# A change to a kernel

A Trainium2 kernel in Tile. Each change is traced through the code before it is run; then its result is given, and at the end why.

## The inputs

From the reference program:

~~~python
D_MODEL = 1024
BATCH = 1
SEQ = 128
DEPTH = 2
DEC_BATCH = 1
DEC_SEQ = 512
PAST_LEN = 128
GRID_W = 64
D_MIX = D_MODEL
A_HEADS = 4
A_QK = 64
A_V = 2 * A_QK
A_WIDTH = A_HEADS * A_V
B_HEADS = 4
B_DK = 64
B_DV = 64
B_WIDTH = B_HEADS * B_DV
B_QKV = B_HEADS * (2 * B_DK + B_DV)
C_HEADS = 4
C_DK = 64
C_DV = 64
C_KEYS = C_HEADS * C_DK
C_WIDTH = C_HEADS * C_DV
SHORT_CONV = 3
DELTA_CHUNK = 64
HGRN_CHUNK = 16
Q_BLOCK = 128
ROPE_BASE = 10000.0
D_FF = ((8 * D_MODEL // 3 + 255) // 256) * 256
ALPHA = (2 * DEPTH) ** 0.25
BETA_INIT = (8 * DEPTH) ** -0.25
LN_EPS = 1e-5
RMS_EPS = 1e-6
IN_SPLITS = (A_HEADS * 2 * A_QK, A_HEADS * 2 * A_QK, A_WIDTH,
             B_QKV, B_WIDTH, 2 * B_HEADS, 2 * B_HEADS,
             C_KEYS, 2 * C_KEYS, C_WIDTH, C_WIDTH)
D_IN = sum(IN_SPLITS)
kernel_name = 'hybrid_diff_delta_hgrn2_dit_step'
~~~

The reference program's inputs, by name, type and shape:

~~~text
x_prompt: float32 [1, 128, 1024]
x_sample: float32 [1, 512, 1024]
cache_attn_k: float32 [1, 2, 128, 4, 128]
cache_attn_v: float32 [1, 2, 128, 4, 128]
state_delta: float32 [1, 2, 2, 4, 64, 64]
state_hgrn: float32 [1, 2, 2, 4, 64, 64]
c: float32 [1, 1024]
c_ctx: float32 [1024]
w_mod: float32 [2, 1024, 6144]
b_mod: float32 [2, 6144]
w_in: float32 [2, 1024, 3856]
conv_w: float32 [2, 3, 768]
delta_a_log: float32 [2, 2, 4]
delta_dt_bias: float32 [2, 2, 4]
delta_norm: float32 [2, 64]
hgrn_lb: float32 [2, 2, 256]
hgrn_norm: float32 [2, 64]
diff_lambda: float32 [2, 4, 64]
diff_norm: float32 [2, 128]
w_out: float32 [2, 1024, 1024]
ln_g: float32 [2, 2, 1024]
ln_b: float32 [2, 2, 1024]
w_ffn_in: float32 [2, 1024, 5632]
w_ffn_out: float32 [2, 2816, 1024]
~~~

## The kernel

This version passes the check below. Parts that the changes do not touch are left out, as marked.

~~~python
import math
from contextlib import ExitStack
import numpy as np
import concourse.bass as bass
import concourse.tile as tile
from concourse import mybir
from concourse._compat import with_exitstack
F32 = mybir.dt.float32
F32R = mybir.dt.float32r
U8 = mybir.dt.uint8
AF = mybir.ActivationFunctionType
ALU = mybir.AluOpType
AX = mybir.AxisListType
PSUM = bass.MemoryType.PSUM
DRAM = bass.MemoryType.DRAM
P = 128
D = 1024
DEPTH = 2
NLAT = 512
NPRO = 128
NTOK = NLAT + NPRO
NT = NTOK // P
LT = NLAT // P
KT = D // P
DIN = 3856
DFF = 2816
NFF = DFF // P
AH = 4
ALPHA = (2 * DEPTH) ** 0.25
LN_EPS = 1e-5
RMS_EPS = 1e-6
GRID_W = 64
C_AQ, C_AK, C_AV, C_BQKV, C_BG, C_CQ, C_CF, C_CI = 0, 512, 1024, 1536, 2304, 2576, 2832, 3344
NB = 272
FF_PARTS = ((0, 8), (8, 16), (16, 22))
_CONST = {}
def _const_arrays():
    if _CONST:
        return _CONST["f"], _CONST["m"], _CONST["o"]
    r = np.arange(P)[:, None]
    t = np.arange(P)[None, :]
    same = (r // 64) == (t // 64)
    rc = r % 64
    tc = np.arange(64)[None, :]
    parts = {
        "ident": r == t,
# ... lines 47 to 67 left out
    d = np.arange(P) % 64
    pos = np.where((d < half)[:, None], (tok // GRID_W)[None, :], (tok % GRID_W)[None, :]).astype(np.float32)
    ang = pos * inv_freq[d % nf][:, None]
    sgn = np.where((d % half) < nf, -1.0, 1.0).astype(np.float32)[:, None]
    parts["cos"] = np.cos(ang)
    parts["sin"] = np.sin(ang) * sgn
    offs, cols, n = {}, [], 0
    for k, a in parts.items():
        a = np.ascontiguousarray(np.broadcast_to(a, (P, a.shape[1])).astype(np.float32))
        offs[k] = (n, n + a.shape[1])
        n += a.shape[1]
        cols.append(a)
    m = [((rc // (2 * b)) == (tc // (2 * b))) & ((rc // b) != (tc // b)) for b in (1, 2, 4, 8, 16, 32)]
    _CONST["f"] = np.concatenate(cols, 1)
# ... lines 82 to 92 left out
):
# ... lines 94 to 96 left out
    cp = ctx.enter_context(tc.tile_pool(name="cp", bufs=1, side="left"))
    praw = ctx.enter_context(tc.tile_pool(name="praw", bufs=3, side="left"))
    phl = ctx.enter_context(tc.tile_pool(name="phl", bufs=4, side="left"))
    dr = ctx.enter_context(tc.tile_pool(name="dr", bufs=1, space=DRAM))
    PS = {}
    def psum_phase(name, tags, alias):
        if PS:
            PS["cm"].__exit__(None, None, None)
            PS.clear()
        PS["cm"] = tc.tile_pool(name=f"ps_{name}", bufs=1, space=PSUM, reuse_waits="tile")
        PS["pool"] = PS["cm"].__enter__()
        PS["tags"] = tags
        PS["alias"] = alias
    def psB(cls, name):
        t = PS["alias"].get(cls, cls)
        banks, bufs = PS["tags"][t]
        assert banks == 2
        return PS["pool"].tile([P, 2, 512], F32, tag=f"ps_{t}", bufs=bufs, name=name)
    def psS(cls, name):
        t = PS["alias"].get(cls, cls)
        banks, bufs = PS["tags"][t]
        if banks == 2:
            return psB(cls, name)[:, 0, :]
        return PS["pool"].tile([P, 512], F32, tag=f"ps_{t}", bufs=bufs, name=name)
    psum_phase("init", {"B": (2, 2), "S": (1, 4)}, {"t": "B", "m": "S", "x": "S"})
    V, A, G, S = nc.vector, nc.scalar, nc.gpsimd, nc.sync
    def mm(out, lhsT, rhs, start=True, stop=True):
        nc.tensor.matmul(out, lhsT, rhs, start=start, stop=stop)
    def tt(eng, out, a, b, op):
        eng.tensor_tensor(out, a, b, op)
    def bc(ap, axis, n):
        a = ap.unsqueeze(axis)
        sh = list(a.shape)
        sh[axis] = n
        return a.to_broadcast(sh)
    loaded = {}
    def load_consts(pool, first, last):
        names = list(offs)
        names = names[names.index(first):names.index(last) + 1]
        a, b = offs[first][0], offs[last][1]
        t = pool.tile([P, b - a], F32, tag=f"c_{first}", name=f"c_{first}")
        S.dma_start(t, constf[:, a:b])
        for n in names:
            loaded[n] = t[:, offs[n][0] - a:offs[n][1] - a]
    def K(name):
        return loaded[name]
    load_consts(cp, "ident", "identc")
    hmask = cp.tile([P, 6 * 64], U8, name="hmask")
    hmf = cp.tile([P, 6 * 64], F32, tag="dl", name="hmf")
# ... lines 146 to 148 left out
    NR = 2 * 18 + 8 + 16
    prow = cp.tile([NR, P], F32, name="prow")
    for l in range(DEPTH):
        S.dma_start(prow[18 * l:18 * l + 18, :], conv_w[l].rearrange("t (b p) -> (t b) p", p=P))
    S.dma_start(prow[36:44, :], hgrn_lb.rearrange("d l (b p) -> (d l b) p", p=P))
    S.dma_start(prow[44:52, :], c.rearrange("o (k p) -> (o k) p", p=P))
    S.dma_start(prow[52:60, :], c_ctx.rearrange("(k p) -> k p", p=P))
    pcol = cp.tile([P, NR], F32, name="pcol")
    ps0 = psS("x", "ps_par")
    nc.tensor.transpose(ps0[:, :NR], prow, ident[:NR, :NR])
    V.tensor_copy(pcol, ps0[:, :NR])
    convc = pcol[:, 0:36].rearrange("p (l t b) -> p l t b", l=2, t=3)
    cm = cp.tile([P, KT, 32], F32, name="cm")
# ... lines 162 to 165 left out
    lbm = cp.tile([P, 2, 2], F32, name="lbm")
    lbe = cp.tile([P, 2, DEPTH, 2], F32, name="lbe")
    lbs = cp.tile([P, 2, 2], F32, name="lbs")
# ... lines 169 to 176 left out
    lbv = cp.tile([P, DEPTH, 2, 2], F32, name="lbv")
    lbi = cp.tile([P, DEPTH, 2, 2], F32, name="lbi")
    G.memset(lbv[:, 0], 0.0)
    for l in range(1, DEPTH):
        tt(V, lbv[:, l], lbe[:, :, 0, :], lbe[:, :, l, :], ALU.add)
        tt(V, lbv[:, l], lbv[:, l], lbe[:, :, 0, :], ALU.subtract)
    V.tensor_scalar(lbi, lbv, -1.0, 1.0, ALU.mult, ALU.add)
    nhalf = cp.tile([P, 8], F32, name="nhalf")
    G.memset(nhalf, -0.5)
    prm = []
    for l in range(DEPTH):
        d = {}
        lam_init = 0.8 - 0.6 * math.exp(-0.3 * l)
        dl = cp.tile([P, 2, 2, 64], F32, tag="dl", name=f"dl{l}")
        S.dma_start(dl.rearrange("p a b d -> p (a b d)"),
                    diff_lambda[l].rearrange("f d -> (f d)").partition_broadcast(P))
        pr = cp.tile([P, 2, 64], F32, tag="dlp", name=f"dlp{l}")
        tt(V, pr, dl[:, :, 0, :], dl[:, :, 1, :], ALU.mult)
        sm = cp.tile([P, 2], F32, tag="dls", name=f"dls{l}")
        V.tensor_reduce(sm, pr, axis=AX.X, op=ALU.add)
        A.activation(sm, sm, AF.Exp)
        d["nlam"] = cp.tile([P, 1], F32, name=f"nlam{l}")
        tt(V, d["nlam"], sm[:, 1:2], sm[:, 0:1], ALU.subtract)
        V.tensor_scalar_add(d["nlam"], d["nlam"], -lam_init)
        d["dn"] = cp.tile([P, P], F32, name=f"dn{l}")
        S.dma_start(d["dn"], diff_norm[l].partition_broadcast(P))
        V.tensor_scalar_mul(d["dn"], d["dn"], 1.0 - lam_init)
        for nm, src in (("bn", delta_norm), ("cn", hgrn_norm)):
            d[nm] = cp.tile([P, 64], F32, name=f"{nm}{l}")
            S.dma_start(d[nm], src[l].partition_broadcast(P))
        ga = cp.tile([P, 2, 2, 4], F32, tag="ga", name=f"ga{l}")
# ... lines 208 to 211 left out
        d["ea"] = cp.tile([P, 2, 2, 2], F32, name=f"ea{l}")
        d["dt"] = cp.tile([P, 2, 2, 2], F32, name=f"dt{l}")
# ... lines 214 to 216 left out
        V.tensor_scalar_mul(d["ea"], d["ea"], -1.0)
        prm.append(d)
    modrow = [dr.tile([2, 6 * D], F32, name=f"modrow{l}") for l in range(DEPTH)]
    xs1 = [dr.tile([NTOK, D], F32, name=f"xs_{l}") for l in range(DEPTH)]
    xs2 = [dr.tile([NTOK, D], F32, name=f"xf_{l}") for l in range(DEPTH - 1)]
    osc = [dr.tile([NTOK, D], F32, name=f"osc{l}") for l in range(DEPTH)]
    gsc = [dr.tile([NTOK, 512], F32, name=f"gsc{l}") for l in range(DEPTH)]
    vsc = [dr.tile([NTOK, 512], F32, name=f"vsc{l}") for l in range(DEPTH)]
    cqs = [dr.tile([256, NTOK], F32, name=f"cqs{l}") for l in range(DEPTH)]
    cfs = [dr.tile([512, NTOK], F32, name=f"cfs{l}") for l in range(DEPTH)]
    cis = [dr.tile([NTOK, 256], F32, name=f"cis{l}") for l in range(DEPTH)]
    qksc = [dr.tile([2, AH, P, NTOK], F32, name=f"qksc{l}") for l in range(DEPTH)]
    def xin(l, tau):
        if l > 0:
            return xs2[l - 1][tau * P:(tau + 1) * P, :]
        return x_sample[0, tau * P:(tau + 1) * P, :] if tau < LT else x_prompt[0]
    WB = [3]
    def raw_unit(src, kt, n):
        raw = praw.tile([P, 1024], F32, tag="raw", name="raw")
        rv = raw[:, :kt * n].rearrange("p (k n) -> p k n", k=kt)
        S.dma_start(rv, src)
        return raw, rv
    def unit(src, kt, n):
        raw, _ = raw_unit(src, kt, n)
        hl = phl.tile([P, 2, 1024], F32R, tag="hl", name="hl")
        A.copy(hl[:, 0, :kt * n], raw[:, :kt * n])
        tt(V, hl[:, 1, :kt * n], raw[:, :kt * n], hl[:, 0, :kt * n].bitcast(F32), ALU.subtract)
        return hl[:, :, :kt * n].rearrange("p x (k n) -> p x k n", k=kt)
    PASSES = ((0, 0), (0, 1), (1, 0))
    def gemm_T(u, xT, name):
        out = []
        for h in range(2):
            ps = psS("g", f"{name}_{h}")
            for k in range(KT):
                for i, (wi, xi) in enumerate(PASSES):
                    mm(ps[:, :320], u[:, wi, k, :], xT[:, xi, k, h * 320:(h + 1) * 320],
                       start=(k == 0 and i == 0), stop=(k == KT - 1 and i == 2))
            out.append(ps[:, :320])
        return out
    def gemm_N(ps, n, aT, tau, units, first=True, last=True):
        tot = sum(len(ks) for _, ks in units)
        j = 0
        for u, ks in units:
            for i, k in enumerate(ks):
                for q, (wi, xi) in enumerate(PASSES):
                    mm(ps[:, :n], aT[:, xi, k, tau * P:(tau + 1) * P], u[:, wi, i, :],
                       start=(first and j == 0 and q == 0), stop=(last and j == tot - 1 and q == 2))
                j += 1
    def colunit(w, c0, n=P):
        return unit(w[:, c0:c0 + n].rearrange("(k p) n -> p k n", p=P), KT, n)
    def rowunit(w, k0, nk, c0, n):
        return unit(w[k0 * P:(k0 + nk) * P, c0:c0 + n].rearrange("(k p) n -> p k n", p=P), nk, n)
    def modulation(l, chunks, pool, mtag=("ms", 2), btag=("bm", 2)):
        for j in chunks:
            ps = psS("m", f"psm{l}_{j}")
            for u in range(4):
                _, rv = raw_unit(w_mod[l][u * 256:(u + 1) * 256, j * 512:(j + 1) * 512]
                                 .rearrange("(k p) n -> p k n", p=P), 2, 512)
                for i in range(2):
                    k = 2 * u + i
                    g = 32 * (k % 4)
                    mm(ps[g:g + 32, :], cm[:, k, :], rv[:, i, :], start=(k < 4), stop=(k >= 4))
            ms = pool.tile([P, 512], F32, tag=mtag[0], bufs=mtag[1], name=f"ms{l}_{j}")
            A.copy(ms, ps)
            bm = pool.tile([2, 512], F32, tag=btag[0], bufs=btag[1], name=f"bm{l}_{j}")
            S.dma_start(bm, b_mod[l][j * 512:(j + 1) * 512].partition_broadcast(2))
            ps2 = psS("m", f"psn{l}_{j}")
            mm(ps2[:2, :], K("sel"), ms)
            tt(V, bm, ps2[:2, :], bm, ALU.add)
            S.dma_start(modrow[l][:, j * 512:(j + 1) * 512], bm)
            yield
    def rowload(pool, src, tag):
        t = pool.tile([P, D], F32, tag=tag, bufs=1, name=tag)
        S.dma_start(t, src.partition_broadcast(P))
        return t
    def modvec(l, i, j):
        return modrow[l][j, i * D:(i + 1) * D]
    def to_T(src, xT, tau, name):
        ps = psB("t", name)
        pv = ps.rearrange("p a (b t) -> p (a b) t", t=P)
        for k in range(KT):
            nc.tensor.transpose(pv[:, k, :], src[:, k * P:(k + 1) * P], ident)
        hi = xT[:, 0, :, tau * P:(tau + 1) * P]
        A.copy(hi, pv)
        tt(V, xT[:, 1, :, tau * P:(tau + 1) * P], pv, hi.bitcast(F32), ALU.subtract)
    def affine_rows(pool, l, si, mi, gsrc, bsrc):
        out = []
        for j in range(2):
            sc = rowload(pool, modvec(l, si, j), f"sc{j}")
            sh = rowload(pool, modvec(l, mi, j), f"sh{j}")
            V.tensor_scalar_add(sc, sc, 1.0)
            out.append([sc, sh])
        if gsrc is not None:
            for sc, sh in out:
                tmp = pool.tile([P, D], F32, tag="w4", bufs=WB[0], name="aft")
                tt(G, tmp, sc, bsrc, ALU.mult)
                tt(G, sh, sh, tmp, ALU.add)
                tt(G, sc, sc, gsrc, ALU.mult)
        return out
    def ln_finish(pool, r, st, g, b, dst, rows, xT, tau, name):
        mv = pool.tile([P, 2], F32, tag="mv", bufs=2, name=f"mv{name}")
        V.bn_aggr(mv, st)
        rs = pool.tile([P, 2], F32, tag="rs", bufs=2, name=f"rs{name}")
        V.tensor_scalar_add(rs[:, 0:1], mv[:, 1:2], LN_EPS)
        tt(G, rs[:, 0:1], rs[:, 0:1], nhalf[:, 0:1], ALU.pow)
        V.tensor_scalar(r, r, mv[:, 0:1], rs[:, 0:1], ALU.subtract, ALU.mult)
        if rows is not None:
            xm = pool.tile([P, D], F32, tag="w4", bufs=WB[0], name=f"xm{name}")
            tt(V, xm, r, rows[0], ALU.mult)
            tt(V, xm, xm, rows[1], ALU.add)
            to_T(xm, xT, tau, f"pt{name}")
        xo = pool.tile([P, D], F32, tag="w4", bufs=WB[0], name=f"xo{name}")
        tt(G, xo, r, g, ALU.mult)
        tt(G, xo, xo, b, ALU.add)
        S.dma_start(dst, xo)
    def pipelined(gens, width):
        todo, live = list(gens), []
        while todo or live:
            while todo and len(live) < width:
                live.append(todo.pop(0))
            for g in list(live):
                if next(g, 0) == 0:
                    live.remove(g)
                yield
    def hgrn_local(l, taus, hp, st, hqm):
        X = {}
        for tau in taus:
            tsl = slice(tau * P, (tau + 1) * P)
            n_ = f"{l}_{tau}"
            q = hp.tile([P, 4, P], F32, tag="hQ", bufs=NT, name=f"hq{n_}")
            f = hp.tile([P, 4, P], F32, tag="hf", bufs=NT, name=f"hf{n_}")
            v = hp.tile([P, 256], F32, tag="hv", bufs=NT, name=f"hv{n_}")
# ... lines 349 to 353 left out
            Kr = hp.tile([P, 4, P], F32, tag="hK", bufs=NT, name=f"hK{n_}")
            T = hp.tile([P, 4, P], F32, tag="hT", bufs=NT, name=f"hT{n_}")
            aD = hp.tile([P, 4, 64], F32, tag="haD", bufs=NT, name=f"haD{n_}")
            X[tau] = dict(q=q, f=f, v=v, Q=q, K=Kr, T=T, aD=aD, Tv=f, To=0)
        def diag(x, rhs, nm):
            ps = psS("h", nm)
            pv = ps[:, :256].rearrange("p (h t) -> p h t", t=64)
            for h in range(4):
                for c_ in range(2):
                    cs = slice(64 * c_, 64 * c_ + 64)
                    mm(pv[cs, h, :], x["K"][:, h, cs], rhs[:, h, cs])
            return pv
        for tau in taus:
            x = X[tau]
            V.tensor_scalar(x["K"], x["f"], -1.0, 1.0, ALU.mult, ALU.add)
            tt(V, x["aD"], diag(x, x["q"], f"ph0_{l}_{tau}"), bc(K("identc"), 1, 4), ALU.mult)
            tt(G, x["Q"], x["q"], x["f"], ALU.mult)
        yield
        for i, n in enumerate((1, 2, 4, 8, 16, 32, 64)):
            nb = P // (2 * n)
            for tau in taus:
                x = X[tau]
                Q, Kr, T, Tv = x["Q"], x["K"], x["T"], x["Tv"]
                def half(ap, d, u):
                    return ap[64 * d:64 * d + 64].rearrange("p h (b u n) -> p h b u n", u=2, n=n)[:, :, :, u, :]
# ... lines 379 to 384 left out
                else:
                    aT = hp.tile([P, 4, P], F32, tag="haT", bufs=NT, name=f"haT{l}_{tau}")
# ... lines 387 to 399 left out
                    def tb(u):
                        y = Tv[64 * d:64 * d + 64].rearrange("p h (b u) -> p h b u", u=2)[:, :, :, u]
                        return y.unsqueeze(3).to_broadcast([64, 4, nb, n])
# ... lines 403 to 409 left out
        for tau in taus:
# ... lines 411 to 416 left out
            kn = hp.tile([P, 4, P], F32, tag="hkn", bufs=1, name=f"hkn{n_}")
# ... lines 418 to 422 left out
            Ab = hp.tile([P, 4, 64], F32, tag="hA", bufs=NT, name=f"hA{n_}")
# ... lines 424 to 426 left out
    def head_norm_out(l, tau, o, gcol, pool, name):
        sq = pool.tile([P, 4, 64], F32, tag="hn_sq", bufs=2, name=f"sq{name}")
        tt(G, sq, o, o, ALU.mult)
        ss = pool.tile([P, 4], F32, tag="hn_ss", bufs=2, name=f"ss{name}")
        V.tensor_reduce(ss, sq, axis=AX.X, op=ALU.add)
        V.tensor_scalar(ss, ss, 1.0 / 64, RMS_EPS, ALU.mult, ALU.add)
        tt(G, ss, ss, nhalf[:, 0:4], ALU.pow)
        gt = pool.tile([P, 4, 64], F32, tag="hn_g", bufs=1, name=f"g{name}")
        S.dma_start(gt.rearrange("p h d -> p (h d)"), gsc[l][tau * P:(tau + 1) * P, gcol:gcol + 256])
        tt(V, o, o, bc(ss, 2, 64), ALU.mult)
        tt(G, o, o, gt, ALU.mult)
        S.dma_start(osc[l][tau * P:(tau + 1) * P, 512 + gcol:768 + gcol], o.rearrange("p h d -> p (h d)"))
    def hgrn(l, hp, hqm):
        st, Sst = {}, [hp.tile([P, 4, 64], F32, name=f"hS{l}_{t}") for t in range(LT)]
        for d in range(2):
            S.dma_start(Sst[0 if d == 0 else LT - 1][64 * d:64 * d + 64],
                        state_hgrn[0, l, d].rearrange("h k v -> k h v"))
        def out(tau):
            Q, _, _, aT, v = st[tau]
            ps = psS("h", f"pho{l}_{tau}")
            for h in range(4):
                hs = slice(h * 64, h * 64 + 64)
                if tau < LT:
                    mm(ps[:, hs], Q[:, h, :], Sst[tau][:, h, :], start=True, stop=False)
                mm(ps[:, hs], aT[:, h, :], v[:, hs], start=(tau == LT), stop=True)
            o = hp.tile([P, 4, 64], F32, tag="ho", bufs=1, name=f"ho{l}_{tau}")
            A.copy(o.rearrange("p h d -> p (h d)"), ps[:, :256])
            head_norm_out(l, tau, o, 256, hp, f"h{l}_{tau}")
        yield from hgrn_local(l, list(range(NT)), hp, st, hqm)
        for d in range(2):
            S.dma_start(new_state_hgrn[0, l, d].rearrange("h k v -> k h v"), st[LT][2][64 * d:64 * d + 64])
        out(LT)
        yield
        for i in range(LT - 1):
            for d in range(2):
                a = i if d == 0 else LT - 1 - i
                b = a + 1 if d == 0 else a - 1
                ds_ = slice(64 * d, 64 * d + 64)
                tt(V, Sst[b][ds_], Sst[a][ds_], bc(st[a][1][ds_], 2, 64), ALU.mult)
                tt(V, Sst[b][ds_], Sst[b][ds_], st[a][2][ds_], ALU.add)
        for tau in range(LT):
            out(tau)
            yield
    def delta_prep(l, cv, bb, dp):
        R = {}
        ps = psS("d1", f"pds{l}")
        for tau in range(NT):
            tsl = slice(tau * P, (tau + 1) * P)
            sq = dp.tile([P, 4, P], F32, tag="t2k", bufs=8, name=f"dsq{l}_{tau}")
# ... lines 476 to 478 left out
        rn = dp.tile([P, 2, NT, 2, 2], F32, name=f"rn{l}")
        for tau in range(NT):
# ... lines 481 to 483 left out
        nh = dp.tile([P, 2 * NT * 4], F32, name=f"nh{l}")
        G.memset(nh, -0.5)
        tt(G, rn.rearrange("p k t e a -> p (k t e a)"), rn.rearrange("p k t e a -> p (k t e a)"), nh, ALU.pow)
        rq8 = dp.tile([P, NT, 2, 2], F32, name=f"rq8{l}")
# ... lines 488 to 490 left out
        beta = dp.tile([P, NT, 8], F32, name=f"beta{l}")
        g = dp.tile([P, NT, 8], F32, name=f"dg{l}")
        t1 = dp.tile([P, NT, 8], F32, name=f"dt1{l}")
# ... lines 494 to 500 left out
        A.activation(t1, t1, AF.Ln, bias=1.0)
# ... lines 502 to 505 left out
        ps = psS("d1", f"pdc{l}")
# ... lines 507 to 515 left out
        ex = dp.tile([P, 4, NT, 8], F32, name=f"dex{l}")
        A.activation(ex.rearrange("p k t j -> p (k t j)"), ps[:, :4 * NT * 8], AF.Exp)
        R["eb"], R["ebl"] = ex[:, 0], ex[:, 1]
        gl = dp.tile([P, 2, NT, 4], F32, name=f"dgl{l}")
# ... lines 520 to 522 left out
        sM = dp.tile([P, NT, 8], F32, name=f"dsM{l}")
        sv = dp.tile([P, NT, 8], F32, name=f"dsv{l}")
        sk = dp.tile([P, NT, 8], F32, name=f"dsk{l}")
        for d in range(2):
            def v(x):
                return x.rearrange("p t (e d a) -> p t e d a", e=2, d=2)[:, :, :, d, :]
# ... lines 529 to 533 left out
    def delta_local(l, tau, cv, R, dp, st):
        tsl = slice(tau * P, (tau + 1) * P)
        n_ = f"{l}_{tau}"
        def t2k(name):
            return dp.tile([P, 2, 2, 2, 64], F32, tag="t2k", bufs=8, name=f"{name}{n_}")
        def flat(t):
            return t.rearrange("p e d a s -> p (e d a) s")
# ... lines 541 to 554 left out
        E, ET = expo
        ps = psB("d2", f"pdkq{n_}")
# ... lines 557 to 564 left out
        M = t2k("M")
        mi = K("minc").rearrange("p (d s) -> p d s", d=2)
        AT = st["AT"]
# ... lines 568 to 573 left out
        def masked(b, nm):
            mb = t2k(nm)
            for e in range(2):
                tt(G, mb[:, e], M[:, e], bc(lv[:, b], 2, 2), ALU.mult)
            return mb
        Z = masked(0, "Z")
        tt(V, flat(Z), K("identc").unsqueeze(1).to_broadcast([P, 8, 64]), flat(Z), ALU.subtract)
        X = t2k("X")
        V.transpose(X.rearrange("p e d a s -> p (e d a s)"), Z.rearrange("p e d a s -> p (e d a s)"))
        for b in range(1, 6):
# ... lines 584 to 590 left out
            Y = t2k(f"Y{b}")
# ... lines 592 to 600 left out
            if b < 5:
                Zn = t2k(f"Z{b}")
                V.transpose(Zn.rearrange("p e d a s -> p (e d a s)"), X.rearrange("p e d a s -> p (e d a s)"))
                Z = Zn
        ps = psS("d1", f"pdt{n_}")
# ... lines 606 to 609 left out
        vn = dp.tile([P, 2, 2, 64], F32, tag="dvn", bufs=2, name=f"dvn{n_}")
# ... lines 611 to 617 left out
        ps = psS("d1", f"pdu{n_}")
# ... lines 619 to 624 left out
        ps = psB("d2", f"pdw{n_}")
# ... lines 626 to 633 left out
    def delta_step(l, ns, Sin, Sout, R, st, dp, name):
        ps = psB("dc", f"pdc{name}")
# ... lines 636 to 648 left out
        kd = dp.tile([P, 2, 2, 64], F32, tag="dkd", bufs=2, name=f"dkd{name}")
        for d, (tau, c_, cs) in enumerate(where):
            eb = R["ebl"][cs, tau].rearrange("p (e d a) -> p e d a", e=2, d=2)[:, :, d, :]
            tt(G, kd[cs], st["kn"][cs, tau], bc(eb, 3, 64), ALU.mult)
        for d, (tau, c_, cs) in enumerate(where):
# ... lines 654 to 658 left out
        for d, (tau, c_, cs) in enumerate(where):
# ... lines 660 to 667 left out
    def delta_out(l, tau, cv, R, st, Sn, dp):
# ... lines 669 to 678 left out
        o = dp.tile([P, 2, 2, 64], F32, tag="do", bufs=2, name=f"do{n_}")
        ps = psB("d2", f"pdqs{n_}")
# ... lines 681 to 689 left out
        t = dp.tile([P, 2, 2, 2, 64], F32, tag="t2k", bufs=8, name=f"dqs{n_}")
# ... lines 691 to 696 left out
        oh = dp.tile([P, 4, 64], F32, tag="doh", bufs=1, name=f"doh{n_}")
# ... lines 698 to 700 left out
    def delta(l, cv, bb, dp):
        R = delta_prep(l, cv, bb, dp)
        st = {
            "AT": dp.tile([P, NT, 2, 2, 2, 64], F32, name=f"dAT{l}"),
            "u": dp.tile([P, NT, 2, 2, 2, 64], F32, name=f"du{l}"),
            "wT": dp.tile([P, NT, 4, P], F32, name=f"dwT{l}"),
            "kn": dp.tile([P, NT, 2, 2, 64], F32, name=f"dkn{l}"),
        }
        NCH = 2 * LT
        Ss = dp.tile([P, 2, NCH, 2, 64], F32, name=f"dSs{l}")
# ... lines 711 to 714 left out
        Sp = dp.tile([P, 2, 2, 2, 64], F32, name=f"dSp{l}")
        Sf = dp.tile([P, 2, 2, 64], F32, name=f"dSf{l}")
        G.memset(Sp, 0.0)
        done = set()
        def local(tau):
            yield from delta_local(l, tau, cv, R, dp, st)
            done.add(tau)
        def need(*taus):
            while not done.issuperset(taus):
                yield
        def out(tau):
            if tau < LT:
                delta_out(l, tau, cv, R, st, lambda n: Ss[:, :, n], dp)
            else:
                delta_out(l, tau, cv, R, st, lambda n: Sp[:, :, n - 2 * LT], dp)
# ... lines 730 to 752 left out
    def attn_tail(l, h, row0, ps_o, r, ap_, name):
        dn = prm[l]["dn"]
        sm = ap_.tile([P, 4], F32, tag="asm", bufs=4, name=f"asm{name}")
        junk = ap_.tile([P, P], F32, tag="ajk", bufs=1, name=f"ajk{name}")
        o = ap_.tile([P, P], F32, tag="ao", bufs=3, name=f"ao{name}")
        A.copy(o, ps_o)
        A.activation(junk, o, AF.Square, accum_out=sm[:, 0:1])
# ... lines 760 to 765 left out
    def softmax_pair(l, views, nk, ap_, name):
        nm = ap_.tile([P, 2], F32, tag="anm", bufs=4, name=f"anm{name}")
        r = ap_.tile([P, 2], F32, tag="ar", bufs=4, name=f"ar{name}")
        es = []
        for m in range(2):
            V.tensor_reduce(nm[:, m:m + 1], views[m], axis=AX.XY if len(views[m].shape) == 3 else AX.X,
                            op=ALU.max, negate=True)
            e = ap_.tile([P, NTOK], F32, tag="ae", bufs=5, name=f"ae{name}_{m}")
# ... lines 774 to 778 left out
        ri = ap_.tile([P, 3], F32, tag="ari", bufs=4, name=f"ari{name}")
# ... lines 780 to 783 left out
    def attention(l, h, ap_):
        n_ = f"{l}_{h}"
        qf = ap_.tile([P, NTOK], F32, tag="aqf", bufs=1, name=f"aqf{n_}")
        kf = ap_.tile([P, NTOK], F32, tag="akf", bufs=1, name=f"akf{n_}")
        S.dma_start(qf, qksc[l][0, h])
        S.dma_start(kf, qksc[l][1, h])
        vf = ap_.tile([P, NT + 1, P], F32, tag="avf", bufs=2, name=f"avf{n_}")
# ... lines 791 to 793 left out
        ck = ap_.tile([P, P], F32, tag="ack", bufs=1, name=f"ack{n_}")
        S.dma_start(ck, cache_attn_k[0, l, :, h, :])
        qh = ap_.tile([P, 2, NLAT], F32R, tag="aqh", bufs=2, name=f"aqh{n_}")
        kh = ap_.tile([P, 2, NTOK], F32R, tag="akh", bufs=2, name=f"akh{n_}")
        ps = psS("pt", f"pack{n_}")
        nc.tensor.transpose(ps[:, :P], ck, ident)
        nc.tensor.transpose(ps[:, P:2 * P], kf[:, NLAT:], ident)
        kp = ap_.tile([P, P], F32, tag="akp", bufs=1, name=f"akp{n_}")
        A.copy(kp, ps[:, P:2 * P])
        S.dma_start(new_attn_k[0, l, :, h, :], kp)
        A.copy(qh[:, 0], qf[:, :NLAT])
        tt(V, qh[:, 1], qf[:, :NLAT], qh[:, 0].bitcast(F32), ALU.subtract)
        A.copy(kh[:, 0, :NLAT], kf[:, :NLAT])
        A.copy(kh[:, 0, NLAT:], ps[:, :P])
        tt(V, kh[:, 1, :NLAT], kf[:, :NLAT], kh[:, 0, :NLAT].bitcast(F32), ALU.subtract)
        tt(V, kh[:, 1, NLAT:], ps[:, :P], kh[:, 0, NLAT:].bitcast(F32), ALU.subtract)
        for qt in range(LT):
            nn = f"{n_}_{qt}"
            views = []
            for m in range(2):
                ms = slice(64 * m, 64 * m + 64)
                ps = psB("as", f"pas{nn}_{m}")
                for i, (qi, ki) in enumerate(PASSES):
                    for hf in range(2):
                        mm(ps[:, hf, :320], qh[ms, qi, qt * P:(qt + 1) * P], kh[ms, ki, hf * 320:(hf + 1) * 320],
                           start=(i == 0), stop=(i == 2))
                views.append(ps[:, :, :320])
            p, ri = softmax_pair(l, views, NTOK, ap_, nn)
            pt = psS("pt", f"pat{nn}").rearrange("p (b t) -> p b t", t=P)
            po = psS("po", f"pao{nn}")
            for kt in range(LT):
                nc.tensor.transpose(pt[:, kt, :], p[:, kt * P:(kt + 1) * P], ident)
            nc.tensor.transpose(po[:, P:2 * P], p[:, LT * P:], ident)
            pT = ap_.tile([P, NT, P], F32, tag="apT", bufs=2, name=f"apT{nn}")
            A.copy(pT[:, :LT], pt)
            A.copy(pT[:, LT], po[:, P:2 * P])
            for kt in range(NT):
                mm(po[:, :P], pT[:, kt, :], vf[:, kt if kt < LT else NT],
                   start=(kt == 0), stop=(kt == NT - 1))
            attn_tail(l, h, qt * P, po[:, :P], ri[:, 0:1], ap_, nn)
            yield
        nn = f"{n_}_p"
        ps = psB("as", f"pas{nn}")
        for m in range(2):
            ms = slice(64 * m, 64 * m + 64)
            mm(ps[:, m, :P], qf[ms, NLAT:], kf[ms, NLAT:])
        p, ri = softmax_pair(l, [ps[:, 0, :P], ps[:, 1, :P]], P, ap_, nn)
        ps = psS("pt", f"pat{nn}")
        nc.tensor.transpose(ps[:, :P], p[:, :P], ident)
        pT = ap_.tile([P, NT, P], F32, tag="apT", bufs=2, name=f"apT{nn}")
        A.copy(pT[:, 0], ps[:, :P])
        po = psS("po", f"pao{nn}")
        mm(po[:, :P], pT[:, 0], vf[:, LT])
        attn_tail(l, h, NLAT, po[:, :P], ri[:, 0:1], ap_, nn)
    def pool(name, side):
        cm_ = tc.tile_pool(name=name, bufs=1, side=side, reuse_waits="tile")
        return cm_, cm_.__enter__()
    def close(cm_):
        cm_.__exit__(None, None, None)
    xTc, xTp = pool("xT_0", "left")
    xT = xTp.tile([P, 2, KT, NTOK], F32R, name="xT0")
    ic, ip = pool("init", "right")
    for _ in modulation(0, range(0, 4), ip):
        pass
    rows = affine_rows(ip, 0, 1, 0, None, None)
    for tau in range(NT):
        xt = ip.tile([P, D], F32, tag="xt", bufs=3, name=f"xt{tau}")
        S.dma_start(xt, xin(0, tau))
        xm = ip.tile([P, D], F32, tag="xmi", bufs=2, name=f"xmi{tau}")
        rw = rows[0 if tau < LT else 1]
        tt(V, xm, xt, rw[0], ALU.mult)
        tt(G, xm, xm, rw[1], ALU.add)
        to_T(xm, xT, tau, f"pti{tau}")
    close(ic)
    def halves(t):
        return t.rearrange("p (h t) -> p h t", h=2)
    def evac(z, ps, func, scale=1.0):
        for hf in range(2):
            A.activation(halves(z)[:, hf], ps[hf], func, scale=scale)
    def gate_out(l, src, nrm, tau, gcol, wp):
        gt = wp.tile([P, 4, 64], F32, tag="gt", bufs=1, name=f"gt{l}_{tau}_{gcol}")
        A.activation(gt.rearrange("p h d -> p (h d)"), src, AF.Silu)
        tt(G, gt, gt, bc(nrm, 1, 4), ALU.mult)
        S.dma_start(gsc[l][tau * P:(tau + 1) * P, gcol:gcol + 256], gt.rearrange("p h d -> p (h d)"))
    def proj_B(l, xT, cv, bb, wp):
        W = w_in[l]
        for i in range(6):
            ps = gemm_T(colunit(W, C_BQKV + i * P), xT, f"pbq{l}_{i}")
            cb = wp.tile([P, 644], F32, tag="cb", bufs=2, name=f"cb{l}_{i}")
            for z in (0, 513, 643):
                G.memset(cb[:, z:z + (2 if z == 513 else 1)], 0.0)
            A.copy(cb[:, 1:321], ps[0])
            A.copy(cb[:, 321:513], ps[1][:, :192])
            A.copy(cb[:, 515:643], ps[1][:, 192:])
            ca = wp.tile([P, 642], F32, tag="ca", bufs=2, name=f"ca{l}_{i}")
            G.tensor_scalar(ca, cb[:, 1:643], convc[:, l, 1, i:i + 1], None, ALU.mult)
            V.scalar_tensor_tensor(ca, cb[:, 0:642], convc[:, l, 0, i:i + 1], ca, ALU.mult, ALU.add)
            V.scalar_tensor_tensor(ca, cb[:, 2:644], convc[:, l, 2, i:i + 1], ca, ALU.mult, ALU.add)
            A.activation(cv[:, i, :NLAT], ca[:, :NLAT], AF.Silu)
            A.activation(cv[:, i, NLAT:], ca[:, 514:642], AF.Silu)
        us = [(rowunit(W, k0, nk, C_BG, NB), list(range(k0, k0 + nk))) for k0, nk in ((0, 3), (3, 3), (6, 2))]
        for tau in range(NT):
            ps = psS("n", f"pbg{l}_{tau}")
            gemm_N(ps, NB, xT, tau, us)
            gate_out(l, ps[:, :256], prm[l]["bn"], tau, 0, wp)
            for kd in range(2):
                V.tensor_copy(bb[:, tau, kd].rearrange("p (e d a) -> p e d a", e=2, d=2),
                              ps[:, 256 + 8 * kd:264 + 8 * kd].rearrange("p (d a e) -> p e d a", d=2, e=2))
    def proj_C(l, xT, wp):
        W = w_in[l]
        for i in range(4):
            ps = gemm_T(colunit(W, C_CF + i * P), xT, f"pcf{l}_{i}")
            d_, a_ = i // 2, i % 2
            z = wp.tile([P, NTOK], F32, tag="cb", bufs=2, name=f"cf{l}_{i}")
            evac(z, ps, AF.Sigmoid)
            V.tensor_scalar(z, z, lbi[:, l, d_, a_:a_ + 1], lbv[:, l, d_, a_:a_ + 1], ALU.mult, ALU.add)
            S.dma_start(cfs[l][i * P:(i + 1) * P, :], z)
            yield
        for i in range(2):
            ps = gemm_T(colunit(W, C_CQ + i * P), xT, f"pcq{l}_{i}")
            z = wp.tile([P, NTOK], F32, tag="cb", bufs=2, name=f"cq{l}_{i}")
# ... lines 915 to 917 left out
        us = [(rowunit(W, 2 * i, 2, C_CI, 512), [2 * i, 2 * i + 1]) for i in range(4)]
        for tau in range(NT):
            ps = psS("n", f"pci{l}_{tau}")
            gemm_N(ps, 512, xT, tau, us)
            z = wp.tile([P, 256], F32, tag="ca", bufs=2, name=f"ci{l}_{tau}")
# ... lines 923 to 926 left out
    def proj_A(l, xT, wp):
        W = w_in[l]
        us = [(rowunit(W, 2 * i, 2, C_AV, 512), [2 * i, 2 * i + 1]) for i in range(4)]
        for tau in range(NT):
            ps = psS("n", f"pav{l}_{tau}")
            gemm_N(ps, 512, xT, tau, us)
            avt = wp.tile([P, 512], F32, tag="ca", bufs=2, name=f"avt{l}_{tau}")
# ... lines 934 to 940 left out
        for h in range(AH):
            for qk, c0, sc in ((0, C_AQ, 0.125), (1, C_AK, 1.0)):
                ps = gemm_T(colunit(W, c0 + h * P), xT, f"paq{l}_{h}_{qk}")
                z = wp.tile([P, NTOK], F32, tag="cb", bufs=2, name=f"az{l}_{h}_{qk}")
                evac(z, ps, AF.Copy, sc)
                zs = wp.tile([P, NLAT], F32, tag="ca", bufs=2, name=f"azs{l}_{h}_{qk}")
                V.stream_shuffle(zs, z[:, :NLAT], swap)
                tt(G, zs, zs, sinT, ALU.mult)
                tt(V, z[:, :NLAT], z[:, :NLAT], cosT, ALU.mult)
                tt(V, z[:, :NLAT], z[:, :NLAT], zs, ALU.add)
                S.dma_start(qksc[l][qk, h], z)
                yield
    def run(*gens):
        gens = list(gens)
        while gens:
            for g in list(gens):
                for _ in range(g[1]):
                    if next(g[0], 0) == 0:
                        gens.remove(g)
                        break
    for l in range(DEPTH):
        dc, dp = pool(f"D{l}", "right")
        cv = dp.tile([P, 6, NTOK], F32, name=f"cv{l}")
        bb = dp.tile([P, NT, 2, 8], F32, name=f"bb{l}")
        load_consts(dp, "le", "sin")
        psum_phase(f"M0{l}", {"g": (1, 4), "n": (1, 4)}, {})
        proj_B(l, xT, cv, bb, dp)
        def mods():
            yield from modulation(l, range(4, 12), dp, ("cb", 2), ("ca", 2))
            if l + 1 < DEPTH:
                yield from modulation(l + 1, range(0, 4), dp, ("cb", 2), ("ca", 2))
        def proj_AC():
            yield from proj_A(l, xT, dp)
            yield from proj_C(l, xT, dp)
        psum_phase(f"M1{l}", {"g": (1, 2), "d1": (1, 2), "d2": (2, 1), "dc": (2, 1)}, {"n": "g", "m": "g"})
        loc, chn = delta(l, cv, bb, dp)
        run((loc, 2), (chn, 1), (proj_AC(), 1),
            (mods(), 1))
        close(dc)
        close(xTc)
        hc, hp = pool(f"H{l}", "right")
        hqm = [[hp.tile([P, 4, P], F32, name=f"hqm{l}_{i}_{j}") for j in range(2)] for i in range(6)]
        for t_ in hqm:
            G.memset(t_[0], 0.0)
            G.memset(t_[1], 0.0)
        tc_, ap_ = pool(f"T{l}", "left")
        def attn():
            for h in range(AH):
                yield from attention(l, h, ap_)
        psum_phase(f"M2{l}", {"as": (2, 2), "pt": (1, 1), "po": (1, 1), "h": (1, 2)}, {})
        run((hgrn(l, hp, hqm), 1), (attn(), 2))
        close(tc_)
        close(hc)
        psum_phase(f"M3{l}", {"n": (1, 4), "t": (2, 2)}, {})
        x2c, x2p = pool(f"x2_{l}", "left")
        xT2 = x2p.tile([P, 2, KT, NTOK], F32R, name=f"xT2_{l}")
        oc, op_ = pool(f"o{l}", "right")
        oT = op_.tile([P, 2, KT, NTOK], F32R, name=f"oT{l}")
        lc, lp = pool(f"L{l}", "left")
        WB[0] = 3
        for tau in range(NT):
            on = lp.tile([P, D], F32, tag="w4", bufs=WB[0], name=f"on{l}_{tau}")
            S.dma_start(on, osc[l][tau * P:(tau + 1) * P, :])
            to_T(on, oT, tau, f"pto{l}_{tau}")
        lg, lb_ = rowload(lp, ln_g[l, 0], "lg"), rowload(lp, ln_b[l, 0], "lb")
        rows = affine_rows(lp, l, 4, 3, lg, lb_)
        r = [None] * NT
        st = [None] * NT
        def residual(ps, gate, x, rt, nh, stt):
            cs = slice(nh * 512, (nh + 1) * 512)
            tmp = lp.tile([P, 512], F32, tag="rt", bufs=2, name="rt")
            tt(V, tmp, ps, gate, ALU.mult)
            V.scalar_tensor_tensor(rt[:, cs], x[:, cs], ALPHA, tmp, ALU.mult, ALU.add)
            if stt is not None:
                V.bn_stats(stt[:, nh, :], rt[:, cs])
        for nh in range(2):
            gm = []
            for j in range(2):
                g_ = lp.tile([P, 512], F32, tag=f"gm{j}", bufs=1, name=f"gm{l}_{nh}_{j}")
                S.dma_start(g_, modrow[l][j, 2 * D + nh * 512:2 * D + nh * 512 + 512].partition_broadcast(P))
                gm.append(g_)
            us = [(rowunit(w_out[l], 2 * i, 2, nh * 512, 512), [2 * i, 2 * i + 1]) for i in range(4)]
            for tau in range(NT):
                if nh == 0:
                    r[tau] = lp.tile([P, D], F32, tag="r", bufs=NT, name=f"r{l}_{tau}")
                    st[tau] = lp.tile([P, 2, 6], F32, tag="st", bufs=NT, name=f"st{l}_{tau}")
                    S.dma_start(r[tau], xin(l, tau))
                ps = psS("n", f"pop{l}_{nh}_{tau}")
                gemm_N(ps, 512, oT, tau, us)
                j = 0 if tau < LT else 1
                residual(ps, gm[j], r[tau], r[tau], nh, st[tau])
                if nh == 1:
                    ln_finish(lp, r[tau], st[tau], lg, lb_, xs1[l][tau * P:(tau + 1) * P, :], rows[j], xT2, tau,
                              f"a{l}_{tau}")
        close(lc)
        close(oc)
        psum_phase(f"F{l}", {"g": (1, 4), "n": (1, 2), "t": (2, 1)}, {})
        fc, fp = pool(f"F{l}", "right")
        h_ = fp.tile([P, 2, 8, NTOK], F32R, name=f"h{l}")
        rF = [fp.tile([P, D], F32, tag="rF", bufs=NT, name=f"rF{l}_{t}") for t in range(NT)]
        stF = [fp.tile([P, 2, 6], F32, tag="stF", bufs=NT, name=f"stF{l}_{t}") for t in range(NT)]
        Wi, Wo = w_ffn_in[l], w_ffn_out[l]
        xTc2 = None
        for part, (f0, f1) in enumerate(FF_PARTS):
            nk = f1 - f0
            last = part == len(FF_PARTS) - 1
            if part == 0:
                for t in range(NT):
                    S.dma_start(rF[t], xs1[l][t * P:(t + 1) * P, :])
            for f in range(f0, f1):
                ps = gemm_T(colunit(Wi, f * P), xT2, f"pfg{l}_{f}")
                sg = fp.tile([P, NTOK], F32, tag="sg", bufs=2, name=f"sg{l}_{f}")
                evac(sg, ps, AF.Silu)
                ps = gemm_T(colunit(Wi, DFF + f * P), xT2, f"pfu{l}_{f}")
                for hf in range(2):
                    tt(V, halves(sg)[:, hf], halves(sg)[:, hf], ps[hf], ALU.mult)
                A.copy(h_[:, 0, f - f0, :], sg)
                tt(V, h_[:, 1, f - f0, :], sg, h_[:, 0, f - f0, :].bitcast(F32), ALU.subtract)
            if last:
                close(x2c)
                if l + 1 < DEPTH:
                    xTc2, xTp2 = pool(f"xT_{l + 1}", "left")
                    xTn = xTp2.tile([P, 2, KT, NTOK], F32R, name=f"xT{l + 1}")
                lc, lp = pool(f"M{l}", "left")
                WB[0] = 2 if l + 1 < DEPTH else 3
                lg, lb_ = rowload(lp, ln_g[l, 1], "lg"), rowload(lp, ln_b[l, 1], "lb")
                if l + 1 < DEPTH:
                    rows = affine_rows(lp, l + 1, 1, 0, lg, lb_)
            for nh in range(2):
                us = []
                for k0 in range(0, nk, 2):
                    us.append((rowunit(Wo, f0 + k0, 2, nh * 512, 512), [k0, k0 + 1]))
                cs = slice(nh * 512, (nh + 1) * 512)
                gf = []
                for j in range(2):
                    g_ = fp.tile([P, 512], F32, tag=f"gf{j}", bufs=1, name=f"gf{l}_{part}_{nh}_{j}")
                    S.dma_start(g_, modrow[l][j, 5 * D + nh * 512:5 * D + nh * 512 + 512].partition_broadcast(P))
                    gf.append(g_)
                for tau in range(NT):
                    j = 0 if tau < LT else 1
                    ps = psS("n", f"pfo{l}_{part}_{nh}_{tau}")
                    gemm_N(ps, 512, h_, tau, us)
                    tmp = fp.tile([P, 512], F32, tag="ft", bufs=1, name="ft")
                    tt(V, tmp, ps, gf[j], ALU.mult)
                    if part == 0:
                        V.scalar_tensor_tensor(rF[tau][:, cs], rF[tau][:, cs], ALPHA, tmp, ALU.mult, ALU.add)
                    else:
                        tt(V if last else G, rF[tau][:, cs], rF[tau][:, cs], tmp, ALU.add)
                    if last:
                        V.bn_stats(stF[tau][:, nh, :], rF[tau][:, cs])
                        if nh == 1:
                            if l + 1 < DEPTH:
                                dst = xs2[l][tau * P:(tau + 1) * P, :]
                            else:
                                dst = y_sample[0, tau * P:(tau + 1) * P, :] if tau < LT else y_prompt[0]
                            ln_finish(lp, rF[tau], stF[tau], lg, lb_, dst,
                                      rows[j] if l + 1 < DEPTH else None, xTn if l + 1 < DEPTH else None, tau,
                                      f"f{l}_{tau}")
        close(lc)
        close(fc)
        if l + 1 < DEPTH:
            xTc, xT = xTc2, xTn
    PS["cm"].__exit__(None, None, None)
_INS = ['x_prompt', 'x_sample', 'cache_attn_k', 'cache_attn_v', 'state_delta', 'state_hgrn', 'c', 'c_ctx',
        'w_mod', 'b_mod', 'w_in', 'conv_w', 'delta_a_log', 'delta_dt_bias', 'delta_norm', 'hgrn_lb', 'hgrn_norm',
        'diff_lambda', 'diff_norm', 'w_out', 'ln_g', 'ln_b', 'w_ffn_in', 'w_ffn_out']
_OUTS = [((1, 128, 1024), 'float32'), ((1, 512, 1024), 'float32'), ((1, 2, 128, 4, 128), 'float32'),
         ((1, 2, 128, 4, 128), 'float32'), ((1, 2, 2, 4, 64, 64), 'float32'), ((1, 2, 2, 4, 64, 64), 'float32')]
def kernel(**inputs):
# ... lines 1110 to 1116 left out
    for name, a in ins.items():
        a = np.ascontiguousarray(a)
        arrays[f"in_{name}_dram"] = a
        args.append(nc.dram_tensor(f"in_{name}_dram", a.shape, mybir.dt.from_np(a.dtype), kind="ExternalInput").ap())
    for i, (shape, dtype) in enumerate(_OUTS):
        dt = mybir.dt.from_np(np.dtype(dtype))
        args.append(nc.dram_tensor(f"out_{i}_dram", shape, dt, kind="ExternalOutput").ap())
    with _tile.TileContext(nc, schedule_with_timeline_sim=True) as tc:
        tile_trunk(tc, *args)
    r = _run(nc, [arrays], core_ids=[0])
    return tuple(r.results[0][f"out_{i}_dram"] for i in range(len(_OUTS)))
~~~

## The check

Each version is built for the chip and then run in the instruction-level simulator with its race detector on. The run must end, and the outputs must be finite and agree with the reference within bounds. A version can fail by a data race, a semaphore race, a deadlock, NaN or inf, wrong values, a read of memory that it has not written, or a refusal by the build. The simulator fills memory that was never written with NaN and refuses most reads of bytes that still belong to an earlier tile. Tile gives a tile its slot at its first write; tiles of one tag take their slots in the order in which the code first writes them, while other ready work may be reordered; a deadlock over slots is found when the kernel is built.

## Change 1, to the kernel above

~~~diff
--- before.py
+++ after.py
@@ -97,6 +97,7 @@
     cp = ctx.enter_context(tc.tile_pool(name="cp", bufs=1, side="left"))
     praw = ctx.enter_context(tc.tile_pool(name="praw", bufs=3, side="left"))
     phl = ctx.enter_context(tc.tile_pool(name="phl", bufs=4, side="left"))
+    HL = {"seq": [phl], "i": 0}
     dr = ctx.enter_context(tc.tile_pool(name="dr", bufs=1, space=DRAM))
     PS = {}
     def psum_phase(name, tags, alias):
@@ -238,21 +239,25 @@
         return raw, rv
     def unit(src, kt, n):
         raw, _ = raw_unit(src, kt, n)
-        hl = phl.tile([P, 2, 1024], F32R, tag="hl", name="hl")
+        HL["i"] += 1
+        hl = HL["seq"][HL["i"] % len(HL["seq"])].tile([P, 2, 1024], F32R, tag="hl", name="hl")
         A.copy(hl[:, 0, :kt * n], raw[:, :kt * n])
         tt(V, hl[:, 1, :kt * n], raw[:, :kt * n], hl[:, 0, :kt * n].bitcast(F32), ALU.subtract)
         return hl[:, :, :kt * n].rearrange("p x (k n) -> p x k n", k=kt)
     PASSES = ((0, 0), (0, 1), (1, 0))
+    def gemm_Ts(us, xT, name):
+        out = [[] for _ in us]
+        for h in range(2):
+            for j, u in enumerate(us):
+                ps = psS("g", f"{name}_{j}_{h}")
+                for k in range(KT):
+                    for i, (wi, xi) in enumerate(PASSES):
+                        mm(ps[:, :320], u[:, wi, k, :], xT[:, xi, k, h * 320:(h + 1) * 320],
+                           start=(k == 0 and i == 0), stop=(k == KT - 1 and i == 2))
+                out[j].append(ps[:, :320])
+        return out
     def gemm_T(u, xT, name):
-        out = []
-        for h in range(2):
-            ps = psS("g", f"{name}_{h}")
-            for k in range(KT):
-                for i, (wi, xi) in enumerate(PASSES):
-                    mm(ps[:, :320], u[:, wi, k, :], xT[:, xi, k, h * 320:(h + 1) * 320],
-                       start=(k == 0 and i == 0), stop=(k == KT - 1 and i == 2))
-            out.append(ps[:, :320])
-        return out
+        return gemm_Ts([u], xT, name)[0]
     def gemm_N(ps, n, aT, tau, units, first=True, last=True):
         tot = sum(len(ks) for _, ks in units)
         j = 0
@@ -319,14 +324,15 @@
         rs = pool.tile([P, 2], F32, tag="rs", bufs=2, name=f"rs{name}")
         V.tensor_scalar_add(rs[:, 0:1], mv[:, 1:2], LN_EPS)
         tt(G, rs[:, 0:1], rs[:, 0:1], nhalf[:, 0:1], ALU.pow)
-        V.tensor_scalar(r, r, mv[:, 0:1], rs[:, 0:1], ALU.subtract, ALU.mult)
         if rows is not None:
             xm = pool.tile([P, D], F32, tag="w4", bufs=WB[0], name=f"xm{name}")
-            tt(V, xm, r, rows[0], ALU.mult)
-            tt(V, xm, xm, rows[1], ALU.add)
+            V.scalar_tensor_tensor(xm, r, mv[:, 0:1], rows[0], ALU.subtract, ALU.mult)
+            V.scalar_tensor_tensor(xm, xm, rs[:, 0:1], rows[1], ALU.mult, ALU.add)
             to_T(xm, xT, tau, f"pt{name}")
+        V.scalar_tensor_tensor(rs[:, 1:2], mv[:, 0:1], -1.0, rs[:, 0:1], ALU.mult, ALU.mult)
         xo = pool.tile([P, D], F32, tag="w4", bufs=WB[0], name=f"xo{name}")
-        tt(G, xo, r, g, ALU.mult)
+        A.activation(xo, r, AF.Identity, scale=rs[:, 0:1], bias=rs[:, 1:2])
+        tt(G, xo, xo, g, ALU.mult)
         tt(G, xo, xo, b, ALU.add)
         S.dma_start(dst, xo)
     def pipelined(gens, width):
@@ -850,7 +856,7 @@
         return cm_, cm_.__enter__()
     def close(cm_):
         cm_.__exit__(None, None, None)
-    xTc, xTp = pool("xT_0", "left")
+    xTc, xTp = pool("xT_0", "right")
     xT = xTp.tile([P, 2, KT, NTOK], F32R, name="xT0")
     ic, ip = pool("init", "right")
     for _ in modulation(0, range(0, 4), ip):
@@ -991,21 +997,23 @@
         run((hgrn(l, hp, hqm), 1), (attn(), 2))
         close(tc_)
         close(hc)
-        psum_phase(f"M3{l}", {"n": (1, 4), "t": (2, 2)}, {})
-        x2c, x2p = pool(f"x2_{l}", "left")
-        xT2 = x2p.tile([P, 2, KT, NTOK], F32R, name=f"xT2_{l}")
-        oc, op_ = pool(f"o{l}", "right")
-        oT = op_.tile([P, 2, KT, NTOK], F32R, name=f"oT{l}")
+        psum_phase(f"M3{l}", {"t": (2, 2), "n": (1, 4)}, {})
+        xTc, xTp = pool(f"xT_{l + 1}", "right")
+        xT = xTp.tile([P, 2, KT, NTOK], F32R, name=f"xT{l + 1}")
+        hx, hxp = pool(f"hx{l}", "left")
+        HL["seq"].append(hxp)
         lc, lp = pool(f"L{l}", "left")
         WB[0] = 3
+        r, st = [], []
         for tau in range(NT):
-            on = lp.tile([P, D], F32, tag="w4", bufs=WB[0], name=f"on{l}_{tau}")
+            r.append(lp.tile([P, D], F32, tag="r", bufs=NT, name=f"r{l}_{tau}"))
+            st.append(lp.tile([P, 2, 6], F32, tag="st", bufs=NT, name=f"st{l}_{tau}"))
+        for tau in range(NT):
+            on = lp.tile([P, D], F32, tag="on", bufs=3, name=f"on{l}_{tau}")
             S.dma_start(on, osc[l][tau * P:(tau + 1) * P, :])
-            to_T(on, oT, tau, f"pto{l}_{tau}")
+            to_T(on, xT, tau, f"pto{l}_{tau}")
         lg, lb_ = rowload(lp, ln_g[l, 0], "lg"), rowload(lp, ln_b[l, 0], "lb")
         rows = affine_rows(lp, l, 4, 3, lg, lb_)
-        r = [None] * NT
-        st = [None] * NT
         def residual(ps, gate, x, rt, nh, stt):
             cs = slice(nh * 512, (nh + 1) * 512)
             tmp = lp.tile([P, 512], F32, tag="rt", bufs=2, name="rt")
@@ -1022,25 +1030,21 @@
             us = [(rowunit(w_out[l], 2 * i, 2, nh * 512, 512), [2 * i, 2 * i + 1]) for i in range(4)]
             for tau in range(NT):
                 if nh == 0:
-                    r[tau] = lp.tile([P, D], F32, tag="r", bufs=NT, name=f"r{l}_{tau}")
-                    st[tau] = lp.tile([P, 2, 6], F32, tag="st", bufs=NT, name=f"st{l}_{tau}")
                     S.dma_start(r[tau], xin(l, tau))
                 ps = psS("n", f"pop{l}_{nh}_{tau}")
-                gemm_N(ps, 512, oT, tau, us)
+                gemm_N(ps, 512, xT, tau, us)
                 j = 0 if tau < LT else 1
                 residual(ps, gm[j], r[tau], r[tau], nh, st[tau])
                 if nh == 1:
-                    ln_finish(lp, r[tau], st[tau], lg, lb_, xs1[l][tau * P:(tau + 1) * P, :], rows[j], xT2, tau,
+                    ln_finish(lp, r[tau], st[tau], lg, lb_, xs1[l][tau * P:(tau + 1) * P, :], rows[j], xT, tau,
                               f"a{l}_{tau}")
         close(lc)
-        close(oc)
-        psum_phase(f"F{l}", {"g": (1, 4), "n": (1, 2), "t": (2, 1)}, {})
+        psum_phase(f"F{l}", {"g": (1, 6), "t": (2, 1)}, {"n": "g"})
         fc, fp = pool(f"F{l}", "right")
         h_ = fp.tile([P, 2, 8, NTOK], F32R, name=f"h{l}")
         rF = [fp.tile([P, D], F32, tag="rF", bufs=NT, name=f"rF{l}_{t}") for t in range(NT)]
         stF = [fp.tile([P, 2, 6], F32, tag="stF", bufs=NT, name=f"stF{l}_{t}") for t in range(NT)]
         Wi, Wo = w_ffn_in[l], w_ffn_out[l]
-        xTc2 = None
         for part, (f0, f1) in enumerate(FF_PARTS):
             nk = f1 - f0
             last = part == len(FF_PARTS) - 1
@@ -1048,19 +1052,16 @@
                 for t in range(NT):
                     S.dma_start(rF[t], xs1[l][t * P:(t + 1) * P, :])
             for f in range(f0, f1):
-                ps = gemm_T(colunit(Wi, f * P), xT2, f"pfg{l}_{f}")
+                pg, pu = gemm_Ts([colunit(Wi, f * P), colunit(Wi, DFF + f * P)], xT, f"pf{l}_{f}")
                 sg = fp.tile([P, NTOK], F32, tag="sg", bufs=2, name=f"sg{l}_{f}")
-                evac(sg, ps, AF.Silu)
-                ps = gemm_T(colunit(Wi, DFF + f * P), xT2, f"pfu{l}_{f}")
+                evac(sg, pg, AF.Silu)
                 for hf in range(2):
-                    tt(V, halves(sg)[:, hf], halves(sg)[:, hf], ps[hf], ALU.mult)
+                    tt(V, halves(sg)[:, hf], halves(sg)[:, hf], pu[hf], ALU.mult)
                 A.copy(h_[:, 0, f - f0, :], sg)
                 tt(V, h_[:, 1, f - f0, :], sg, h_[:, 0, f - f0, :].bitcast(F32), ALU.subtract)
             if last:
-                close(x2c)
-                if l + 1 < DEPTH:
-                    xTc2, xTp2 = pool(f"xT_{l + 1}", "left")
-                    xTn = xTp2.tile([P, 2, KT, NTOK], F32R, name=f"xT{l + 1}")
+                HL["seq"].pop()
+                close(hx)
                 lc, lp = pool(f"M{l}", "left")
                 WB[0] = 2 if l + 1 < DEPTH else 3
                 lg, lb_ = rowload(lp, ln_g[l, 1], "lg"), rowload(lp, ln_b[l, 1], "lb")
@@ -1094,12 +1095,11 @@
                             else:
                                 dst = y_sample[0, tau * P:(tau + 1) * P, :] if tau < LT else y_prompt[0]
                             ln_finish(lp, rF[tau], stF[tau], lg, lb_, dst,
-                                      rows[j] if l + 1 < DEPTH else None, xTn if l + 1 < DEPTH else None, tau,
+                                      rows[j] if l + 1 < DEPTH else None, xT, tau,
                                       f"f{l}_{tau}")
         close(lc)
         close(fc)
-        if l + 1 < DEPTH:
-            xTc, xT = xTc2, xTn
+    close(xTc)
     PS["cm"].__exit__(None, None, None)
 _INS = ['x_prompt', 'x_sample', 'cache_attn_k', 'cache_attn_v', 'state_delta', 'state_hgrn', 'c', 'c_ctx',
         'w_mod', 'b_mod', 'w_in', 'conv_w', 'delta_a_log', 'delta_dt_bias', 'delta_norm', 'hgrn_lb', 'hgrn_norm',
~~~

### Trace

1. The hunks, in the diff's order.
 - `HL = {"seq": [phl], "i": 0}` is a rotation over pools for the split weights.
 - `unit` takes its `hl` tile ([P, 2, 1024] F32R, 8 KiB per partition) from `HL["seq"][HL["i"] % len(HL["seq"])]`.
 - `gemm_Ts` handles several units per half; `gemm_T` wraps it. PSUM tag `g`.
 - `ln_finish` leaves `r` unnormalized, uses `scalar_tensor_tensor` for `xm`, writes `rs[:, 1:2]`, and uses an Identity activation for `xo`.
 - Pool `xT_0` moves to the right side.
 - M3: `xT_{l+1}` on the right replaces `xT2` and `oT`; pool `hx{l}` on the left joins `HL["seq"]`; `r` and `st` tiles are created early; `on` gets its own tag with 3 buffers.
 - Output projection: `gemm_N` reads `xT`, and `ln_finish` writes `xT`.
 - F phase: PSUM tags become `g` (1, 6) and `t` (2, 1), with `n` aliased to `g`; the gate and up products go through `gemm_Ts`.
 - Last part: `HL["seq"].pop()`, `close(hx)`; the final `ln_finish` writes `xT`; `close(xTc)` stands after the loop.

2. The pool stacks. Does any pool close beneath a newer one on its side? Right side, l=0: xT_0, init, init closed, D0, D0 closed, xT_0 closed, H0, H0 closed, xT_1, F0, F0 closed, D1, D1 closed, xT_1 closed, H1, H1 closed, xT_2, F1, F1 closed, xT_2 closed. Left side: T0, T0 closed, hx0, L0, L0 closed, hx0 closed, M0, M0 closed. Every close is of the top pool.

3. PSUM banks. M3 is 2·2 + 4 = 8. F is 6 + 2 = 8. M0 and M1 are untouched. `gemm_Ts` with two units takes four `g` tiles per f, and six slots exist. Evacuation by `evac` and the V multiplications frees them. This closes.

4. Space. M3 loses one 40 KiB tile and gains 8 KiB for `hx` and 12 KiB for `on`. F keeps one 40 KiB `xT` where it had `xT2`, and adds 8 KiB of `hx` until the last part, when `hx` is closed before M opens. There the former version closed `x2` and, for l=0, opened another 40 KiB xT; for l=1 it opened none, so the 40 KiB is extra in that part. Elsewhere growth is small.

5. `xT` in place in the output projection. Does `ln_finish` overwrite columns still to be read? At nh=1, tau=0, `gemm_N(ps, 512, xT, 0, us)` reads columns 0:128, then `to_T(xm, xT, 0, ...)` writes 0:128. For tau=1 the reads are columns 128:256, and for tau=4 they are 512:640. All nh=0 reads were traced earlier. Tile tracks the write after read on the same tile, so the order holds. In the FFN, `xT` is last read by `gemm_Ts` at f=21, before the `for nh` loop of the last part writes it. For l=1 `rows` is None, so `xT` is not written there.

6. `ln_finish` arithmetic. `xm = (r - mean)*rows[0]`, then `xm*rs + rows[1]`: the same value as before. `rs[:, 1:2] = mean*-1*rs`, and Identity with scale rs and bias -mean*rs gives (r-mean)*rs. Both [P, 1] operands are written before the activation; the Trainium skill's ScalarE page permits per-partition pointer scale and bias. `r` need not be normalized for any later read. `rs` is [P, 2], so column 1 exists.

7. `r` and `st` are created before use. Their first writes are `S.dma_start(r[tau], xin(l, tau))` and `bn_stats` at nh=0, five tiles on five slots each. Closed.

8. The rotation. How many slots does `hxp` give to tag `hl`? `pool` is `tc.tile_pool(name=name, bufs=1, side=side, reuse_waits="tile")`, and the call `.tile([P, 2, 1024], F32R, tag="hl", name="hl")` passes no `bufs`. So `hxp` has one slot of `hl`; `phl` has four.
 While `len(HL["seq"])` is 1, the index is 0 and everything comes from `phl`. After the append, the index is `i % 2`, alternating strictly.

9. Two units live in the FFN's `gemm_Ts` pair: consecutive counts have opposite parity, so one comes from `phl` and one from `hxp`. The next `hxp` unit waits for the previous pair's matmuls, which need nothing from it. This is progress, though serialized.

10. Four units live in the output projection: `us = [(rowunit(w_out[l], 2 * i, 2, nh * 512, 512), ...) for i in range(4)]`, with l=0, nh=0. Four consecutive counts put two units in `phl` and two in `hxp`, whatever the starting parity. Call the units u0 to u3; the `hxp` pair is either (u0, u2) or (u1, u3).
 Take (u1, u3). u1's `A.copy(hl[:, 0, ...])` takes the only slot. u3's `A.copy` needs that slot, hence the release of u1, which depends on all of u1's readers. Those include the matmuls of `gemm_N` for tau = 0, 1, 2, 3 and 4.

11. Could the scheduler run all of u1's readers before u3 is written? tau=4's matmuls write `psS("n", "pop0_0_4")`. Tag `n` has 4 slots in M3, all held by tau 0 to 3. The fifth tile needs tau=0's tile released, after `residual` reads `ps` for tau=0. That read follows the complete tau=0 accumulation, whose last units include u3's matmuls. u3's matmuls need u3 written, and that needs u1's slot. The cycle is u3 write → u1 release → tau=4 matmul → `n` slot → tau=0 residual → tau=0 matmuls on u3 → u3 write. Reordering does not break it.
 With (u0, u2) the same chain holds: u2's write needs u0's last reader at tau=4, which needs tau=0's bank, which needs u2's matmuls.

12. Do earlier phases fail first? Before M3 of layer 0 only `phl` is in the rotation, `gemm_T` issues the same matmuls in the same order as before, and the moved side of `xT_0` changes no access. The left-out lines of `attention`, `delta_*` and the rest are unchanged.

13. Weighing. The in-place `xT` and the new normalization close. The one-slot `hl` in `hx0` fails on every schedule, at the first output projection, nh=0, and the slot cycle would be found when the kernel is built. The FFN's `Wo` units (four per nh while nk=8) would form the same kind of demand in parts 0 and 1, later. The forecast is a deadlock over slots.

Verdict before the run: it deadlocks (chance of passing: 3 in 100).

### Result

The version deadlocked.

~~~text
DeadlockException: Deadlock detected!
Tile hl_6672 (needed by I-6673, InstTensorCopy from kernel.py::244) is waiting for a slot of tag 'hl' (without tag= or offset=, a tile's tag is its name) of pool 'hx0' (bufs=1); all of that tag's slots are held by hl_6662.
Tile raw_7143 (needed by I-7144, InstDMACopy from kernel.py::238) is waiting for a slot of tag 'raw' (without tag= or offset=, a tile's tag is its name) of pool 'praw' (bufs=3); all of that tag's slots are held by raw_6670, raw_6834, raw_6844.
Tile gm0_1_0_6825 (needed by I-6826, InstDMACopy from kernel.py::1028) is waiting for a slot of tag 'gm0' of pool 'L0' (bufs=1); all of that tag's slots are held by gm0_0_0_6651.
Tile gm0_1_1_6827 (needed by I-6828, InstDMACopy from kernel.py::1028) is waiting for a slot of tag 'gm1' of pool 'L0' (bufs=1); all of that tag's slots are held by gm0_0_1_6653.
Tile pop0_0_4_6796 (needed by I-6797, InstMatmult from kernel.py::125) is waiting for a slot of tag 'ps_n' of pool 'ps_M30' (bufs=4); all of that tag's slots are held by pop0_0_0_6676, pop0_0_1_6706, pop0_0_2_6736, pop0_0_3_6766.
If the tiles on a line above must be live at the same time, raise bufs= for their tag or give some of them another tag.
  line 1124, in kernel: with _tile.TileContext(nc, schedule_with_timeline_sim=True) as tc:
~~~

## Trying a fix

Steps 8, 10 and 11 found this. hl_6662 and hl_6672 are u1 and u3, sharing one hx0 slot; pop0_0_4_6796 lacks a ps_n bank. Two hl slots in hx close it, and also serve the four Wo units of parts 0 and 1.

~~~diff
--- before.py
+++ after.py
@@ -241,5 +241,6 @@
         raw, _ = raw_unit(src, kt, n)
         HL["i"] += 1
-        hl = HL["seq"][HL["i"] % len(HL["seq"])].tile([P, 2, 1024], F32R, tag="hl", name="hl")
+        hi = HL["i"] % len(HL["seq"])
+        hl = HL["seq"][hi].tile([P, 2, 1024], F32R, tag="hl", bufs=(4, 2)[hi], name="hl")
         A.copy(hl[:, 0, :kt * n], raw[:, :kt * n])
         tt(V, hl[:, 1, :kt * n], raw[:, :kt * n], hl[:, 0, :kt * n].bitcast(F32), ALU.subtract)
~~~

Four alternating units need two slots in each pool; index 1, hx, now gives two and phl keeps four. For its `hl` slots in hx the next nh waits for the previous nh's matmuls. The last part's three Wo units use phl alone. The hx pool grows from 8 KiB to 16 KiB, and M3 still stays below the original, which held two 40 KiB tiles. Residual risk: a fault in the new normalization or in-place xT that the deadlock hid. Chance of passing: 88 in 100.

The patched version passed the check.

The run confirms that two `hl` slots in `hx0` close the cycle, and that the new normalization and the in-place `xT` pass together with it; no hunk was tested alone, and the patched version was not run on a chip. The patch cures the fault: it adds no ordering and keeps the rotation, for 8 KiB more per partition in `hx`. `(4, 2)[hi]` ties the counts to list order; Opening `hx` with `bufs=2` gives the same slots, but the helper `pool` takes no `bufs` as written, and that form was not run.

## Why change 1 failed

The rule comes from the message and the code: tiles that one group of readers uses together need that many slots of their tag, unless every reader of the earlier tile can finish before the later one is written. Here the readers at tau=4 cannot, for want of a fifth `n` slot. Before the change all four units came from `phl`, whose `bufs=4` gave each its own slot.

On a chip. The build stops while the instructions are being ordered, so no program exists and nothing reaches a chip.

The trace in hindsight. The forecast was right. Steps 8, 10 and 11 decided it, and the ids settle step 10's open parity as the (u1, u3) case.

Step 13 overreaches with "would form the same kind of demand in parts 0 and 1". Two `hx0` units are indeed wanted there, but phase F gives tag `g` six slots and five accumulators are needed, so step 11's link through the fifth bank is missing. One slot was not run there; the patched version has two `hl` slots in `hx0` anyway.

Step 6 says "the same value as before" of `xm`. That holds only up to rounding, because the multiplication by `rs` now comes after the one by `rows[0]`. The check compares within bounds, and the patched version stays inside them.

To carry over. When a change spreads a tag's tiles over several pools, count the slots in each pool (a pool's default `bufs` applies where the call names none) against the tiles of one group that land there. Then follow whether every reader of the earlier tile can finish before the later tile is written, counting the PSUM slots those readers need.
